# A change to a kernel

A Trainium2 kernel in raw Bass. Each change is traced through the code before it is run; then its result is given, and at the end why.

## The inputs

From the reference program:

~~~python
D_MODEL = 1024
BATCH = 1
SEQ = 512
DEPTH = 2
DEC_BATCH = 8
DEC_SEQ = 1
PAST_LEN = 4096
PAGE_SIZE = 128
D_MIX = 2 * D_MODEL
CONV_WIDTH = 4
CHUNK = 64
NORM_EPS = 1e-6
SSD_WIDTH = D_MIX // 2
SSD_HEAD_DIM = 64
SSD_HEADS = SSD_WIDTH // SSD_HEAD_DIM
SSD_GROUPS = 2
SSD_HPG = SSD_HEADS // SSD_GROUPS
SSD_STATE = 128
SSD_CONV_DIM = SSD_WIDTH + 2 * SSD_GROUPS * SSD_STATE
RET_WIDTH = D_MIX // 4
RET_HEADS = 4
RET_HEAD_DIM = RET_WIDTH // RET_HEADS
ROPE_BASE = 10000.0
LRU_WIDTH = D_MIX // 4
LRU_BLOCKS = 8
LRU_BLOCK_DIM = LRU_WIDTH // LRU_BLOCKS
LRU_C = 8.0
IN_WIDTH = SSD_WIDTH + SSD_CONV_DIM + SSD_HEADS + 4 * RET_WIDTH + 2 * LRU_WIDTH
PEER_KEYS = 128
PEER_EXPERTS = PEER_KEYS * PEER_KEYS
PEER_HEADS = 8
PEER_TOPK = 16
PEER_QUERY_DIM = 256
PEER_HALF = PEER_QUERY_DIM // 2
PEER_TOKEN_BLOCK = 256
kernel_name = 'hymba_ssd_retnet_rglru_peer_step'
~~~

The reference program's inputs, by name, type and shape:

~~~text
x_prompt: float32 [1, 512, 1024]
x_sample: float32 [8, 1, 1024]
state_ssd: float32 [2, 8, 16, 128, 64]
state_ssd_conv: float32 [2, 8, 3, 1536]
state_ret: float32 [2, 8, 4, 128, 128]
state_lru: float32 [2, 8, 512]
state_lru_conv: float32 [2, 8, 3, 512]
norm1_w: float32 [2, 1024]
w_in: float32 [2, 1024, 5648]
ssd_conv_w: float32 [2, 4, 1536]
ssd_conv_b: float32 [2, 1536]
ssd_dt_bias: float32 [2, 16]
ssd_a_log: float32 [2, 16]
ssd_d: float32 [2, 16]
ssd_norm_w: float32 [2, 1024]
lru_conv_w: float32 [2, 4, 512]
lru_conv_b: float32 [2, 512]
lru_wa: float32 [2, 8, 64, 64]
lru_ba: float32 [2, 512]
lru_wi: float32 [2, 8, 64, 64]
lru_bi: float32 [2, 512]
lru_lambda: float32 [2, 512]
w_out: float32 [2, 2048, 1024]
norm2_w: float32 [2, 1024]
peer_wq: float32 [2, 1024, 2048]
peer_keys: float32 [2, 8, 2, 128, 128]
peer_u: float32 [2, 16384, 1024]
peer_v: float32 [2, 16384, 1024]
final_norm_w: float32 [1024]
~~~

## The kernel

This version passes the check below. Parts that the changes do not touch are left out, as marked.

~~~python
from contextlib import ExitStack
import numpy as np
import concourse.bass as bass
from concourse import mybir
F32 = mybir.dt.float32
U32 = mybir.dt.uint32
ACT = mybir.ActivationFunctionType
ALU = mybir.AluOpType
AX = mybir.AxisListType
DEPTH, D, SEQ, NS = 2, 1024, 512, 8
T = SEQ + NS
HALF = T // 2
PAST = 4096
EPS = 1e-6
KT = D // 128
H_SSD, P_SSD, N_SSD = 16, 64, 128
H_RET, D_RET = 4, 128
KEYS, H_PEER, TOPK = 128, 8, 16
HC = 2 * H_PEER
SLOTS = H_PEER * TOPK
CH = 128
NCH = SEQ // CH
XBC, XR, KV, Q, Z, G, GATE = 0, 12, 16, 24, 28, 36, 40
NT = 44
Y_SSD, Y_RET, MIX = 16, 24, 28
UNITS = NT + 16 + 16
RING = 4
TILES_L = 1 + NT + 8 + 16
TT = T // 5
NB, BT = 13, T // 13
QUADS = BT // 4
GRP = 4
# ... lines 33 to 38 stand in the diff
CHEAD = 16
GAMMA_CH = [float((1.0 - 2.0 ** (-5 - h)) ** CH) for h in range(H_RET)]
GAMMA = [float(1.0 - 2.0 ** (-5 - h)) for h in range(H_RET)]
SCALE = D_RET ** -0.5
def decoder_step(nc, x, w, wdt, keys, u_tab, v_tab, cols, heads, cbuf, h0, wblk, s_ssd, s_ret, cst, gates, early,
                 y, o_ssd_p, o_ret_p, o_tail, o_cbuf, o_lru, o_ssd_s, o_ret_s):
    with ExitStack() as ctx:
# ... lines 46 to 49 left out
        xT = sb("xT", [128, KT, T])
        hT = sb("hT", [128, KT, T])
        ring = sb("ring", [128, RING, 8, 128])
        C = sb("C", [128, NCST])
        col = sb("col", [128, NCOL])
# ... lines 55 to 58 left out
        lru0 = sb("lru0", [128, 4, NS])
        lruo = sb("lruo", [128, 4, 1 + NS])
        blk = sb("blk", [128, 8, 128])
        wd = sb("wd", [128, 8, 16])
        eps = sb("eps", [128, 1])
        c8 = sb("c8", [128, 6, 4])
        nA = sb("nA", [H_SSD, 1])
        PN = NT * T
        AN = PN + 11312
        AR = sb("AR", [128, AN])
        P = AR[:, 0:PN].rearrange("p (i t) -> p i t", t=T)
        top = [PN]
        def take(shape):
            n = int(np.prod(shape))
            ap = AR[:, top[0]:top[0] + n]
            top[0] += n
            assert top[0] <= AN, (top[0], AN)
            if len(shape) == 2:
                ap = ap.rearrange("p (a b) -> p a b", b=shape[1])
            if len(shape) == 3:
                ap = ap.rearrange("p (a b c) -> p a b c", b=shape[1], c=shape[2])
            return ap
# ... lines 81 to 93 left out
        S = take((H_SSD, P_SSD))
        Sr = take((H_RET, D_RET))
        top[0] = PN
        rs = take((T,))
# ... lines 98 to 101 left out
        top[0] = PN
        RW = H_SSD * P_SSD + H_SSD + H_RET * D_RET
        tk_s = take((RW,))
        rm_s = take((RW,))
        st_s_t = [take((H_SSD, P_SSD)) for _ in range(2)]
        sr_s_t = [take((H_RET, D_RET)) for _ in range(2)]
        ab_s = take((H_SSD,))
        sdt = take((H_SSD,))
        rows_kept = take((4, T))
# ... lines 111 to 116 stand in the diff
        gijT = take((3, T))
        PEER = top[0]
        qT = take((HC, T))
        kT = take((HC, KEYS))
        qs = take((HC, TT))
        s_sb = take((HC, KEYS))
        s_top = take((HC, TOPK))
        i_u = take((HC, TOPK)).bitcast(U32)
        i_f = take((HC, TOPK))
        c_top = take((H_PEER, TOPK))
        sel = take((H_PEER, TOPK)).bitcast(U32)
        j_u = take((2, SLOTS)).bitcast(U32)
        j_f = take((2, SLOTS))
        gsum = take((2, H_PEER))
        gij = take((3, SLOTS))
        oh = take((SLOTS, TOPK))
# ... lines 133 to 140 stand in the diff
        W = [take((GRP, T)) for _ in range(2)]
        ga = [take((GRP, T)) for _ in range(2)]
        PS = ctx.enter_context(nc.psum_tensor("PS", [128, 8, 512], F32))
        ident, ones = C[:, K_ID:K_ID + 128], C[:, K_ONE:K_ONE + 128]
        iota = C[:, K_IOTA:K_IOTA + 128]
        def halves(bank):
            return PS[:, bank:bank + 2, 0:HALF]
        def two(ap):
            return ap.rearrange("p (h t) -> p h t", h=2)
        def hs(i):
            return slice(i * HALF, (i + 1) * HALF)
        ld_x, ld_small, ld_keys = sem("ld_x"), sem("ld_small"), sem("ld_keys")
        ld_w = [sem(f"ld_w{i}") for i in range(RING)]
        w_free, pj, pj_free = sem("w_free"), sem("pj"), sem("pj_free")
        w_half = sem("w_half")
        n_sq, n_ss, n_rt, n_h = sem("n_sq"), sem("n_ss"), sem("n_rt"), sem("n_h")
# ... lines 157 to 165 left out
        ck_y, ck_yr, ck_ye = sem("ck_y"), sem("ck_yr"), sem("ck_ye")
        ck_st, ck_S, st_p = sem("ck_st"), sem("ck_S"), sem("st_p")
        s_t, s_tk = sem("s_t"), sem("s_tk")
        s_rm, s_bc, s_new = sem("s_rm"), sem("s_bc"), sem("s_new")
        s_y, s_ye = sem("s_y"), sem("s_ye")
        ld_s, st_s = [sem("ld_s0"), sem("ld_s1")], [sem("st_s0"), sem("st_s1")]
        yn_y, yn_sq, yn_ss, yn_rt, yn_m = (sem(f"yn_{n}") for n in ("y", "sq", "ss", "rt", "m"))
        lr_p, lr_a, lr_t = sem("lr_p"), sem("lr_a"), sem("lr_t")
        lr_q, lr_r, lr_h = sem("lr_q"), sem("lr_r"), sem("lr_h")
        states_out, small_out = sem("states_out"), sem("small_out")
        x_mid, st_small = sem("x_mid"), sem("st_small")
        q_in, q_cp, q_s, q_sc = sem("q_in"), sem("q_cp"), sem("q_s"), sem("q_sc")
# ... lines 178 to 180 left out
        g_ab, g_mm, g_cp = sem("g_ab"), sem("g_mm"), sem("g_cp")
        g_out = [sem("g_out0"), sem("g_out1")]
        ld_u, ld_v, ld_g = ([sem(f"ld_{n}{i}") for i in range(2)] for n in "uvg")
        m_h, m_gelu, m_w, m_y, m_acc = (sem(f"m_{n}") for n in ("h", "gelu", "w", "y", "acc"))
# ... lines 185 to 187 left out
        v_seq, a_seq = sem("v_seq"), sem("a_seq")
        def apart(eng):
            eng.sem_inc(passed, 1)
        class Order:
# ... lines 192 to 198 left out
            def mark(self, ins):
                ins.then_inc(self.s, 1)
                self.n += 1
            def settle(self):
                self.eng.wait_ge(self.s, self.n)
                self.settled = self.n
# ... lines 205 to 218 stand in the diff
                sp.sem_inc(s, 1)
            with sp.Fori(0, DEPTH) as l:
                def load_unit(g, s):
                    sp.dma_start(ring[:, s, :, :], w[l, g * RING + s]).then_inc(ld_w[s], 16)
                G_IN, G_OUT, freed, tiles = NT // RING, 4, (NT + 16) * l, l * TILES_L + NT + 1
                with sp.Fori(0, G_IN) as g:
# ... lines 225 to 227 left out
                for g in range(G_OUT + 1):
                    for s in range(RING):
                        if g == 0:
                            sp.wait_ge(w_free, freed + NT + s + 1)
                        elif g % 2:
                            sp.wait_ge(w_half, l * KT + (g // 2) * RING + s + 1)
# ... lines 234 to 236 left out
                with sp.Fori(1, 4) as g:
                    for s in range(RING):
                        sp.wait_ge(w_free, freed + NT + g * RING + s + 1)
                        load_unit(g + G_IN + G_OUT, s)
                def load_u(j, n, b):
                    sp.wait_ge(m_h, n * GRP + H0 - GRP)
                    sp.dma_start(U[b], u_tab[l, j]).then_inc(ld_u[b], 16)
                def load_gates_v(j, n, b):
                    sp.wait_ge(m_w, n * GRP + W0 - GRP)
                    sp.dma_start(gt[b], gates[:, :, bass.ds(j * GRP * BT, GRP * BT)].rearrange("n p c -> p n c")).then_inc(ld_g[b], 16)
                    sp.wait_ge(m_y, n * KT + Y0 - KT)
# ... lines 248 to 251 left out
                with sp.Fori(0, EARLY // 2) as i:
                    for b in range(2):
                        for e in range(GRP):
                            sp.wait_ge(m_gelu, (n0 + i * 2 + b) * GRP + e + 1 + GE0)
# ... lines 256 to 270 left out
                with sp.Fori(0, EARLY // 2) as i:
                    for b in range(2):
                        n = n0 + NG - EARLY + i * 2 + b
                        sp.wait_ge(m_w, n * GRP + W0 - GRP)
                        sp.dma_start(ga[b].rearrange("p e t -> p (e t)"), early[i * 2 + b]).then_inc(ld_a[b], 16)
                        load_gates_v(i * 2 + b, n, b)
            sp.wait_ge(n_h, KT * (2 * DEPTH + 1))
            sp.dma_start(y, hT[:, :, :]).then_inc(st_y, 16)
            sp.wait_ge(st_y, 16)
        @block.gpsimd
        def _(pool):
            with pool.Fori(0, DEPTH) as l:
                pool.wait_ge(m_acc, l * NG * KT + ACC0)
                apart(pool)
                for dst, src in ((col[:, :], cols[l]), (head[:, :], heads[l]), (cb[:, :, :, :], cbuf[l]),
                                 (lru0[:, :, :], h0[l]), (blk[:, :, :], wblk[l]), (wd[:, :, :], wdt[l])):
                    pool.dma_start(dst, src).then_inc(ld_small, 16)
# ... lines 288 to 299 left out
                with pool.Fori(0, NCH) as c:
                    pool.wait_ge(ck_S, 7 * (l * NCH + c) + 1)
                    rows = hT[0:H_SSD, 0:4, 0:SEQ].rearrange("p i (c j) -> p i c j", j=CH)
                    pool.tensor_copy(crow[0:H_SSD, :, :], rows[:, :, c, :]).then_inc(ck_x, 1)
                pool.wait_ge(ck_S, 7 * NCH * (l + 1) + 1)
# ... lines 305 to 308 left out
                pool.sem_inc(states_out, 1)
# ... lines 310 to 313 left out
                pool.dma_start(o_lru[l], lruo[:, :, :]).then_inc(st_small, 16)
                pool.wait_ge(x_mid, KT * l + KT)
                apart(pool)
                pool.dma_start(kT, keys[l]).then_inc(ld_keys, 16)
                pool.wait_ge(st_small, 48 * l + 48)
# ... lines 319 to 325 stand in the diff
            pool.wait_ge(st_small, 48 * DEPTH)
# ... lines 327 to 336 stand in the diff
                for h in range(2):
                    for k in range(8):
                        last = mm(PS[:, 2 * b + h, 0:HALF], ring[:, s, k, :], src[:, k0 + k, hs(h)],
                                  start=(first and k == 0), stop=(final and k == 7), skip_group_check=True)
                return last
# ... lines 342 to 349 stand in the diff
                for h in range(2):
                    for k in range(KT):
                        last = mm(PS[0:H_SSD, 6 + h, 0:HALF], wd[:, k, :], hT[:, k, hs(h)], start=(k == 0), stop=(k == KT - 1))
                last.then_inc(pj, 1)
                def project(g, s):
                    pe.wait_ge(pj_free, tile0 + g * RING + s + 2)
                    unit(l, g, s, s % 2, 0, 8, hT).then_inc(pj, 1)
                with pe.Fori(0, 7) as g:
                    for s in range(RING):
                        project(g, s)
                for i in range(4):
                    project(7, i)
                    pe.wait_ge(raw, 28 * l + 28)
                    for j, t0 in enumerate((KV, Q)):
                        pe.wait_ge(rot_x, l * 8 + i * 2 + 1)
                        for h in range(2):
                            last = mm(PS[:, 4 + 2 * j + h, 0:HALF], C[:, K_PERM:K_PERM + 128],
                                      P[:, t0 + i, hs(h)], start=True, stop=True)
                        last.then_inc(rot_p, 1)
# ... lines 369 to 375 left out
                for i, r in enumerate((R_DT, R_CUM)):
                    last = pe.transpose(PS[0:NS, 7, i * H_SSD:(i + 1) * H_SSD], row(r)[:, SEQ:T], C[0:H_SSD, K_ID:K_ID + H_SSD])
                last.then_inc(s_t, 1)
                with pe.Fori(0, NS // RING) as i:
                    for s in range(RING):
# ... lines 381 to 384 left out
                        pe.wait_ge(s_ye, n + 1)
# ... lines 386 to 389 left out
                        mm(PS[:, 6, :], one, rm_s[0:NS, D + H_SSD:RW], start=True, stop=True).then_inc(s_bc, 1)
# ... lines 391 to 396 left out
                        for h in range(H_RET):
                            last = mm(PS[:, 7, H_SSD + 8 + h:H_SSD + 9 + h], sr_s_t[b][:, h, :], P[:, Q + h, cur],
                                      start=True, stop=True, skip_group_check=True)
                        last.then_inc(s_y, 1)
                for s in range(RING):
                    project(10, s)
                pe.wait_ge(pj_free, tile0 + 1 + NT + 2)
                pe.wait_ge(s_ye, NS * (l + 1) + 1)
                apart(pe)
                with pe.Fori(0, NCH) as c:
                    it = l * NCH + c
                    pe.wait_ge(ck_x, 3 * it + 3)
                    pe.wait_ge(ck_ye, 2 * it + 1)
                    pe.wait_ge(ck_S, 7 * it + 1)
# ... lines 411 to 418 left out
                    for i in range(2):
                        last = pe.transpose(PS[:, 7, i * H_SSD:(i + 1) * H_SSD], crow[0:H_SSD, R_DT + i, :], C[0:H_SSD, K_ID:K_ID + H_SSD])
                    last.then_inc(ck_t, 1)
                    for g in range(2):
                        mm(PS[:, 5, g * CH:(g + 1) * CH], xc[:, 8 + g, :], xc[:, 10 + g, :], start=True, stop=True)
                    for h in range(H_RET):
                        last = mm(PS[:, 6, h * CH:(h + 1) * CH], xc[:, 12 + h, :], xc[:, 20 + h, :], start=True, stop=True)
                    last.then_inc(ck_s, 1)
                    def decays(q):
# ... lines 428 to 438 left out
                        for r in range(4):
# ... lines 440 to 444 left out
                            last = mm(PS[:, cum, o], pick, crow[0:H_SSD, 0, :], start=True, stop=True)
                        last.then_inc(ck_seg, 1)
                    def outputs(q):
# ... lines 448 to 450 left out
                        for r in range(4):
# ... lines 452 to 455 left out
                            last = mm(o, S[:, h, :], ec[:, q % 2, r, :], start=False, stop=True, skip_group_check=True)
                        last.then_inc(ck_y, 1)
# ... lines 458 to 467 left out
                    for h in range(H_RET):
                        o = PS[:, 4, h * CH:(h + 1) * CH]
                        mm(o, vtok[:, h, :], mr[:, h, :], start=True, stop=False, skip_group_check=True)
                        last = mm(o, Sr[:, h, :], xc[:, 20 + h, :], start=False, stop=True, skip_group_check=True)
                    last.then_inc(ck_yr, 1)
                    pe.wait_ge(ck_sc, it + 1)
                    pe.wait_ge(ck_exp, 8 * it + 8)
                    for g in range(2):
                        mm(PS[:, (5, 2)[g], :], btok[:, g, :], vend[:, 8 * g:8 * g + 8, :], start=True, stop=True)
# ... lines 477 to 502 stand in the diff
                        unit(l, NT // RING + 2 * g, s, s, MIX, None, P, final=False).then_inc(w_half, 1)
                    pe.wait_ge(yn_m, 9 * l + 9)
# ... lines 505 to 512 stand in the diff
                    for s in range(RING):
                        pe.wait_ge(pj_free, tile0 + NT + 9 + g * RING + s + 1)
                        unit(l, NT // RING + 4 + g, s, s % 2, 0, 8, hT).then_inc(pj, 1)
                def scores(n, transposed):
                    pe.wait_ge(q_cp, n + 1)
                    pe.wait_ge(q_sc, n + 1)
                    pe.wait_ge(q_tr, transposed + 1)
                    for j in range(HC):
                        last = mm(PS[0:TT, 4 + j // 4, (j % 4) * KEYS:(j % 4 + 1) * KEYS], qs[:, j, :], kT[:, j, :], start=True, stop=True)
                    last.then_inc(q_s, 1)
                def product(n, b, e):
                    pe.wait_ge(m_gelu, n * GRP + e + GE0 - 1)
                    for h in range(2):
                        for k in range(KT):
                            last = mm(PS[:, 2 * (e % 2) + h, 0:HALF], U[b][:, k, e * 128:(e + 1) * 128],
                                      hT[:, k, hs(h)], start=(k == 0), stop=(k == KT - 1))
                    last.then_inc(m_h, 1)
                def products(n, b, loads):
                    pe.wait_ge(ld_u[b], 16 * loads)
                    for e in range(GRP):
                        product(n, b, e)
                def choice(t, more):
# ... lines 535 to 537 left out
                    for b in range(2):
                        products(l * NG + t * 2 + b, b, l * (NG // 2) + t + 1)
# ... lines 540 to 542 left out
                    for j in range(3):
                        last = pe.transpose(PS[:, 4, j * TT:(j + 1) * TT], gij[0:TT, j, :], C[0:TT, K_ID:K_ID + TT])
                    last.then_inc(q_tp, 1)
                pe.wait_ge(ld_keys, 16 * l + 16)
                pe.wait_ge(pj_free, tile0 + TILES_L + 2)
                scores(l * 5, l * 5)
                with pe.Fori(0, 4) as t:
                    choice(t, True)
                choice(4, False)
                def gate_quad(n, q):
# ... lines 553 to 559 stand in the diff
                    for b in range(2):
                        pe.wait_ge(ld_u[b], 16 * (l * (NG // 2) + i + 6))
                        for e in range(GRP):
                            product(l * NG + i * 2 + 10 + b, b, e)
                            for q in range(e * TILE_PAIR // GRP, (e + 1) * TILE_PAIR // GRP):
# ... lines 565 to 567 left out
                pe.wait_ge(g_cp, NB * QUADS * (l + 1) + 2)
                def results(n, b, loads):
                    pe.wait_ge(ld_v[b], 16 * loads)
                    pe.wait_ge(m_w, n * GRP + GRP + W0)
                    for d in range(KT):
                        pe.wait_ge(m_acc, n * KT + d + ACC0 - 1)
                        for h in range(2):
                            for e in range(GRP):
                                last = mm(PS[:, 4 + 2 * (d % 2) + h, 0:HALF], V[b][:, e, d * 128:(d + 1) * 128],
                                          W[b][:, e, hs(h)], start=(e == 0), stop=(e == GRP - 1))
                        last.then_inc(m_y, 1)
                u0, v0, ld0 = l * NG + EARLY, l * NG, l * (NG // 2)
                LATE = NG - EARLY
                products(u0, 0, ld0 + EARLY // 2 + 1)
                with pe.Fori(0, LATE // 2 - 1) as i:
                    products(u0 + i * 2 + 1, 1, ld0 + EARLY // 2 + i + 1)
                    results(v0 + i * 2, 0, ld0 + i + 1)
                    products(u0 + i * 2 + 2, 0, ld0 + EARLY // 2 + i + 2)
                    results(v0 + i * 2 + 1, 1, ld0 + i + 1)
                products(u0 + LATE - 1, 1, ld0 + NG // 2)
# ... lines 588 to 601 stand in the diff
            act.wait_ge(dt_q, 1)
# ... lines 603 to 610 stand in the diff
                    act.wait_ge(pj, tile0 + g * RING + s + 2)
                    own.then(A(two(P[:, g * RING + s, :]), halves(2 * (s % 2)), func))
                    act.sem_inc(pj_free, 1)
                    act.sem_inc(w_free, 1)
                    act.sem_inc(done, 1)
                def activate(g, s, func):
                    act.wait_ge(conv, 16 * l + g * RING + s + 1)
                    A(P[:, g * RING + s, :], cv[:, s % 2, :], func).then_inc(act_x, 1)
                def group_loop(a, b, func, done, post=None, post_func=None):
                    with act.Fori(a, b) as g:
                        own.restart()
                        for s in range(RING):
                            take_tile(g, s, func, done)
                            if post is not None:
                                activate(g - post, s, post_func)
                act.sem_inc(pj_free, 1)
                group_loop(0, 1, ACT.Copy, raw)
                act.wait_ge(dt_q, 2 * l + 2)
                A(row(5), row(5), ACT.Exp, scale=-1.0).then_inc(dt_e, 1)
                A(c8[:, 1, :], c8[:, 1, :], ACT.Exp, scale=-1.0).then_inc(dt_e, 1)
                A(nA[:, :], head[:, 1:2], ACT.Exp).then_inc(dt_e, 1)
                group_loop(1, 4, ACT.Copy, raw)
                act.wait_ge(dt_q, 2 * l + 3)
                A(row(R_TE)[:, 0:SEQ], row(R_TE)[:, 0:SEQ], ACT.Exp).then_inc(dt_e, 1)
                A(row(R_CUM)[:, SEQ:T], row(4)[:, SEQ:T], ACT.Exp).then_inc(dt_e, 1)
                group_loop(4, 7, ACT.Copy, raw, 4, ACT.Silu)
                group_loop(7, 8, ACT.Silu, mixin, 4, ACT.Copy)
                with act.Fori(0, NS // RING) as i:
                    own.restart()
                    for s in range(RING):
# ... lines 641 to 646 left out
                        A(P[:, Y_SSD:Y_SSD + 12, bass.ds(i * RING + s + SEQ, 1)], PS[:, 7, H_SSD:H_SSD + 12].unsqueeze(2), ACT.Copy).then_inc(s_ye, 1)
# ... lines 648 to 651 left out
                with act.Fori(0, NCH) as c:
                    it = l * NCH + c
                    Pc = P[:, :, 0:SEQ].rearrange("p i (c j) -> p i c j", j=CH)
                    act.wait_ge(ck_S, 7 * it + 1)
                    A(xc[:, 0:12, :], Pc[:, XBC:XBC + 12, c, :], ACT.Copy).then_inc(ck_x, 1)
                    act.wait_ge(ck_t, it + 1)
                    act.wait_ge(ck_st, it + 1)
                    A(btok.rearrange("p a b -> p (a b)"), PS[:, 2, 0:2 * CH], ACT.Copy).then_inc(ck_atok, 1)
                    A(vtok.rearrange("p a b -> p (a b)"), PS[:, 4, :], ACT.Copy).then_inc(ck_atok, 1)
                    act.wait_ge(ck_s, it + 1)
                    act.wait_ge(ck_m, 12 * it + 1)
                    A(sc.rearrange("p a b -> p (a b)"), PS[:, 5, 0:2 * CH], ACT.Copy).then_inc(ck_sc, 1)
                    for q in range(4):
                        act.wait_ge(ck_seg, 4 * it + q + 1)
                        if q >= 2:
                            act.wait_ge(ck_y, 4 * it + q - 1)
                            act.wait_ge(ck_m, 12 * it + 3 * (q - 1) + 1)
                        A(dec[:, q % 2, :, :].rearrange("p a b -> p (a b)"), PS[:, 7 - q % 2, :], ACT.Exp).then_inc(ck_exp, 1)
                        A(ec[:, q % 2, :, :].rearrange("p a b -> p (a b)"), PS[:, 2 + q % 2, :], ACT.Exp).then_inc(ck_exp, 1)
                    act.wait_ge(ck_y, 4 * it + 4)
# ... lines 672 to 701 stand in the diff
                with act.Fori(0, 4) as g:
                    own.restart()
                    for s in range(RING):
                        act.wait_ge(pj, tile0 + NT + 9 + g * RING + s + 1)
                        own.then(A(two(qT[:, g * RING + s, :]), halves(2 * (s % 2)), ACT.Copy))
                        act.sem_inc(pj_free, 1)
                        act.sem_inc(w_free, 1)
                        act.sem_inc(q_in, 1)
                def early_gelu(j, e):
                    n = l * NG + j
                    act.wait_ge(m_h, n * GRP + e + 1 + H0)
                    act.wait_ge(a_out[e % 2], 16 * (2 * (l * EARLY + j) + e // 2) + 1)
                    A(two(gh[:, e % 2, :]), halves(2 * (e % 2)), ACT.Gelu).then_inc(m_gelu, 1)
                def take_scores(n):
                    act.wait_ge(q_s, n + 1 + 1)
                    A(s_sb[0:TT, :, :].rearrange("p a b -> p (a b)"), PS[0:TT, 4:8, :].rearrange("p a b -> p (a b)"), ACT.Copy).then_inc(q_sc, 1)
                def choice(t, more):
                    n = l * 5 + t
                    for e in range(GRP):
# ... lines 721 to 725 left out
                        early_gelu(t * 2 + 1, e)
                    act.wait_ge(q_sm, n + 1)
                    A(gij[0:TT, 0, :], gij[0:TT, 0, :], ACT.Exp).then_inc(q_ex, 1)
                    for e in range(2, GRP):
                        early_gelu(t * 2 + 1, e)
# ... lines 731 to 742 stand in the diff
                def store_gates(n, blk_i, b):
                    act.wait_ge(g_cp, n + 2)
                    act.dma_start(gates[blk_i], stage[b].rearrange("p k t -> p (k t)")).then_inc(g_out[b], 16)
                with act.Fori(0, NB // 4) as i:
                    for b in range(2):
                        n = l * NB * QUADS + (i * 2 + b) * TILE_PAIR
                        for e in range(GRP):
                            early_gelu(i * 2 + 10 + b, e)
                            for q in range(e * TILE_PAIR // GRP, (e + 1) * TILE_PAIR // GRP):
# ... lines 752 to 765 left out
                    apart(act)
                    act.wait_ge(a_out[b], 16 * 2 * EARLY * (l + 1) + 1)
                    apart(act)
                with act.Fori(0, NG - EARLY) as i:
                    for e in range(GRP):
# ... lines 771 to 778 stand in the diff
        def _(dve):
            own = Order(dve, v_seq)
            ts, tt, stt = dve.tensor_scalar, dve.tensor_tensor, dve.scalar_tensor_tensor
            def norm(m, w_col):
                dve.wait_ge(n_rt, m + 1)
                own.then(dve.reciprocal(rs, rs))
                for k in range(KT):
                    stt(hT[:, k, :], xT[:, k, :], w_col[:, k:k + 1], rs, ALU.mult, ALU.mult).then_inc(n_h, 1)
            def log1p_of(e, s, w, acc):
                own.then(ts(s, e, 2.0, None, ALU.add))
                own.then(dve.reciprocal(s, s))
                own.then(tt(s, e, s, ALU.mult))
                own.then(tt(w, s, s, ALU.mult))
                own.then(ts(acc, w, 1.0 / 17, None, ALU.mult))
                for k in (15, 13, 11, 9, 7, 5, 3):
                    own.then(stt(acc, acc, 1.0 / k, w, ALU.add, ALU.mult))
                own.then(stt(acc, acc, 1.0, s, ALU.add, ALU.mult))
            dve.memset(eps[:, :], EPS).then_inc(dt_q, 1)
            dve.wait_ge(ld_x, 32)
            with dve.Fori(0, DEPTH) as l:
                own.restart()
                tile0 = l * TILES_L
# ... lines 801 to 813 left out
                dve.sem_inc(dt_q, 1)
# ... lines 815 to 831 left out
                dve.sem_inc(dt_q, 1)
                dve.wait_ge(dt_e, 5 * l + 5)
                tt(row(R_TE)[:, 0:SEQ], row(R_TE)[:, 0:SEQ], row(R_DT)[:, 0:SEQ], ALU.mult).then_inc(dt_r, 1)
                cw = col[:, C_CW:C_CW + 64].rearrange("p (i k) -> p i k", k=4)
                with dve.Fori(0, 4) as g:
                    own.restart()
                    for s in range(RING):
# ... lines 839 to 852 left out
                        dve.sem_inc(conv, 1)
# ... lines 854 to 856 left out
                with dve.Fori(0, 4) as i:
                    own.restart()
                    for j, t0 in enumerate((KV, Q)):
# ... lines 860 to 863 left out
                        tt(X, X, rt[:, j, :], ALU.add).then_inc(rot_x, 1)
# ... lines 865 to 871 left out
                with dve.Fori(0, NS // 2) as i:
                    for b in range(2):
# ... lines 874 to 878 left out
                        ts(rm_s[0:NS, :], tk_s[0:NS, :], C[0:NS, bass.ds(i * 2 + b + K_ID, 1)], None, ALU.mult).then_inc(s_rm, 1)
# ... lines 880 to 891 left out
                        dve.sem_inc(s_new, 1)
                own.restart()
                dve.wait_ge(pj, tile0 + 1 + NT)
# ... lines 895 to 901 left out
                dve.sem_inc(ck_0, 1)
                dve.wait_ge(rot_x, 8 * l + 8 + 1)
                apart(dve)
                with dve.Fori(0, NCH) as c:
# ... lines 906 to 913 left out
                    dve.sem_inc(ck_tok, 1)
                    tt(vdt, X, bc(tok[:, 0, :], P_SSD), ALU.mult).then_inc(ck_tok, 1)
                    tt(vend, X, bc(tok[:, 1, :], P_SSD), ALU.mult).then_inc(ck_tok, 1)
                    tt(kend, PS[:, 3, :].rearrange("p (h j) -> p h j", j=CH), bc(C[:, K_TE:K_TE + 4], CH), ALU.mult).then_inc(ck_tok, 1)
# ... lines 918 to 923 left out
                    for q in range(4):
# ... lines 925 to 928 left out
                        tt(dec[:, q % 2, :, :], dec[:, q % 2, :, :], sc[:, g:g + 1, :].to_broadcast([128, 4, CH]), ALU.mult).then_inc(ck_m, 1)
                        tt(ec[:, q % 2, :, :], ec[:, q % 2, :, :], xc[:, 10 + g:11 + g, :].to_broadcast([128, 4, CH]), ALU.mult).then_inc(ck_m, 1)
                    dve.wait_ge(ck_st, it + 1 + 1)
                    own.then(tt(S, S, bc(cd, P_SSD), ALU.mult))
                    for g in range(2):
                        tt(S[:, 8 * g:8 * g + 8, :], S[:, 8 * g:8 * g + 8, :],
                           PS[:, (5, 2)[g], :].rearrange("p (h q) -> p h q", q=P_SSD), ALU.add).then_inc(ck_S, 1)
                    for h in range(H_RET):
                        stt(Sr[:, h, :], Sr[:, h, :], GAMMA_CH[h], PS[:, 3, h * CH:(h + 1) * CH], ALU.mult, ALU.add).then_inc(ck_S, 1)
                    dve.wait_ge(ck_S, 7 * it + 6 + 1)
                    dve.sem_inc(ck_S, 1)
                own.restart()
                dve.wait_ge(s_ye, NS * (l + 1) + 1)
                dve.wait_ge(ck_ye, 2 * NCH * (l + 1) + 1)
                dve.wait_ge(mixin, 16 * (l + 1))
# ... lines 944 to 972 stand in the diff
                dve.sem_inc(lr_h, 1)
                own.restart()
                with dve.Fori(0, 2) as g:
                    own.restart()
                    for m in range(RING):
                        dve.wait_ge(pj, tile0 + NT + 1 + g * RING + m + 1)
                        X = two(xT[:, g * RING + m, :])
                        own.then(tt(X, X, halves(2 * m), ALU.add))
                        dve.sem_inc(x_mid, 1)
                        dve.sem_inc(pj_free, 1)
                own.restart()
                norm(2 * l + 1, col[:, C_N2:C_N2 + 8])
                with dve.Fori(0, 5) as t:
                    own.restart()
                    n = l * 5 + t
                    R = slice(0, TT)
# ... lines 989 to 1004 left out
                    dve.sem_inc(q_free, 1)
# ... lines 1006 to 1009 left out
                    own.then(tt(c4, pair[:, :, 0, :].unsqueeze(3).to_broadcast(shape), pair[:, :, 1, :].unsqueeze(2).to_broadcast(shape), ALU.add))
                    top16(cand, H_PEER, c_top, sel)
                    sel1 = sel[R].rearrange("p h k -> p (h k)")
                    own.mark(ts(j_u[R, 0, :], sel1, 4, None, ALU.logical_shift_right))
                    own.mark(ts(j_u[R, 1, :], sel1, 15, None, ALU.bitwise_and))
                    dve.wait_ge(q_tp, n + 1)
                    own.then(tt(gij[R, 0, :].rearrange("p (h k) -> p h k", k=TOPK), c_top[R],
                                c_top[R, :, 0:1].to_broadcast([TT, H_PEER, TOPK]), ALU.subtract))
                    dve.sem_inc(q_sm, 1)
                    own.then(dve.tensor_copy(j_f[R], j_u[R]))
                    for side in range(2):
                        own.then(tt(oh[R], C[R, K_IOTA:K_IOTA + TOPK].unsqueeze(1).to_broadcast([TT, SLOTS, TOPK]),
                                    j_f[R, side, :].unsqueeze(2).to_broadcast([TT, SLOTS, TOPK]), ALU.is_equal))
                        oh4 = oh[R].rearrange("p (h k) j -> p h k j", k=TOPK)
                        own.then(tt(oh4, oh4, i_f[R].rearrange("p (h c) j -> p h c j", c=2)[:, :, side, :].unsqueeze(2).to_broadcast(shape), ALU.mult))
                        own.then(dve.tensor_reduce(gij[R, 1 + side, :].unsqueeze(2), oh[R], AX.X, ALU.add))
                    dve.wait_ge(q_ex, n + 1)
                    g3 = gij[R, 0, :].rearrange("p (h k) -> p h k", k=TOPK)
                    own.then(dve.tensor_reduce(gsum[R, 0, :].unsqueeze(2), g3, AX.X, ALU.add))
                    own.then(dve.reciprocal(gsum[R, 1, :], gsum[R, 0, :]))
# ... lines 1030 to 1040 stand in the diff
                    dve.wait_ge(ld_g[b], 16 * loads)
                    if early_loads is not None:
                        dve.wait_ge(ld_a[b], 16 * early_loads)
                    dve.wait_ge(m_y, n * KT + Y0 - KT)
                    for e in range(GRP):
                        if early_loads is None:
                            dve.wait_ge(m_gelu, (n + EARLY) * GRP + e + 1 + GE0)
                        g = gh[:, e % 2, :] if early_loads is None else ga[b][:, e, :]
                        tt(W[b][:, e, :].rearrange("p (n c) -> p n c", c=BT), g.rearrange("p (n c) -> p n c", c=BT),
                           gt[b][:, :, e * BT:(e + 1) * BT], ALU.mult).then_inc(m_w, 1)
                def adding(n):
                    for d in range(KT):
                        dve.wait_ge(m_y, n * KT + d + 1 + Y0)
                        X = two(xT[:, d, :])
                        tt(X, X, halves(4 + 2 * (d % 2)), ALU.add).then_inc(m_acc, 1)
                n0, ld0 = l * NG, l * (NG // 2)
                LATE = NG - EARLY
                gating(n0, 0, ld0 + 1)
                with dve.Fori(0, LATE // 2 - 1) as i:
# ... lines 1060 to 1071 left out
                dve.wait_ge(m_acc, KT * NG * (l + 1) + ACC0)
            own.restart()
            norm(2 * DEPTH, C[:, K_FW:K_FW + 8])
def kernel(**inputs):
# ... lines 1076 to 1105 left out
    blk = np.zeros((DEPTH, 128, 8, 128), np.float32)
# ... lines 1107 to 1150 left out
~~~

## The check

Each version is built for the chip and then run in the instruction-level simulator with its race detector on. The run must end, and the outputs must be finite and agree with the reference within bounds. A version can fail by a data race, a semaphore race, a deadlock, NaN or inf, wrong values, a read of memory that it has not written, or a refusal by the build. The simulator fills memory that was never written with NaN and refuses most reads of bytes that still belong to an earlier tile.

## Change 1, to the kernel above

~~~diff
--- before.py
+++ after.py
@@ -33,6 +33,7 @@
 NG = KEYS // GRP
 EARLY = NG // 2
 TILE_PAIR = 2 * (BT // 4)
+AB = BT
 C_N1, C_N2, C_CW, C_CB, C_D, C_NW, C_BA, C_BI, C_LAM, NCOL = 0, 8, 16, 80, 96, 104, 112, 116, 120, 124
 K_COS, K_SIN, K_PERM, K_ID, K_MASK, K_DM, K_GAM, K_TE, K_IOTA, K_ONE, K_FW, NCST = np.cumsum(
     [0, T, T, 128, 128, 128, 4 * CH, 4 * CH, 4, 128, 128, 8]).tolist()
@@ -111,6 +112,8 @@
         R_CUM, R_NCUM, R_DT, R_TE = range(4)
         def row(i):
             return (rows_kept[0:H_SSD, i, :] if i < 4 else rows_tmp[0:H_SSD, i - 4, :])
+        top[0] = PN + T
+        rr, la, lt = (take((4, T)) for _ in range(3))
         top[0] = 0
         U = [take((8, GRP * 128)) for _ in range(2)]
         gh = take((2, T))
@@ -133,8 +136,8 @@
         cand = take((H_PEER, TOPK * TOPK))
         top[0] = PEER
         stage = [take((KEYS, BT)) for _ in range(2)]
-        Ah = take((8, 128))
-        Bh = take((8, 128))
+        Ah = take((AB, 128))
+        Bh = take((AB, 128))
         top[0] = PEER
         V = [take((GRP, D)) for _ in range(2)]
         gt = [take((NB, GRP * BT)) for _ in range(2)]
@@ -205,14 +208,14 @@
             def then(self, ins):
                 self.mark(ins)
                 self.settle()
-        H0, W0, Y0, GE0, ACC0 = 2 * GRP, 2 * GRP, 2 * KT, 2, 2
+        H0, W0, Y0, GE0, ACC0, G0 = 2 * GRP, 2 * GRP, 2 * KT, 2, KT, AB // 4
         block = ctx.enter_context(nc.Block())
         @block.sync
         def _(sp):
             sp.dma_start(C[:, :], cst).then_inc(ld_x, 16)
             sp.dma_start(xT[:, :, :], x).then_inc(ld_x, 16)
             for s, n in ((w_free, RING), (pj_free, 2), (m_h, H0), (m_w, W0), (m_y, Y0), (m_gelu, GE0), (m_acc, ACC0),
-                         (g_mm, 2), (g_cp, 2)):
+                         (g_mm, G0), (g_cp, 2)):
                 sp.sem_inc(s, n)
             for s in (small_out, states_out, ck_S, ck_ye, ck_st, ck_m, s_new, s_ye, s_bc, act_x, rot_x, q_s, q_sc, q_g, q_tp, q_tr,
                       *st_s, *g_out, *a_out):
@@ -319,7 +322,7 @@
                 pool.sem_inc(small_out, 1)
                 pool.wait_ge(q_in, HC * l + HC)
                 apart(pool)
-                with pool.Fori(0, 5) as t:
+                with pool.Fori(1, 5) as t:
                     pool.wait_ge(q_s, l * 5 + t + 1)
                     pool.tensor_copy(qs, qT.rearrange("p h (t c) -> p h t c", c=TT)[:, :, t, :]).then_inc(q_cp, 1)
             pool.wait_ge(st_p, 32 * DEPTH)
@@ -327,10 +330,11 @@
         @block.tensor
         def _(pe):
             mm = pe.matmul
-            def sums(src, n_tiles, bank):
-                for h in range(2):
-                    for k in range(n_tiles):
-                        last = mm(PS[:, bank + h, 0:HALF], ones, src[:, k, hs(h)], start=(k == 0), stop=(k == n_tiles - 1))
+            def sums(src, bank, done, base):
+                for k in range(KT):
+                    pe.wait_ge(done, base + k + 1)
+                    for h in range(2):
+                        last = mm(PS[:, bank + h, 0:HALF], ones, src[:, k, hs(h)], start=(k == 0), stop=(k == KT - 1))
                 return last
             def unit(l, g, s, b, k0, k1, src, first=True, final=True):
                 pe.wait_ge(ld_w[s], (l * (UNITS // RING) + g) * 16 + 16)
@@ -342,8 +346,7 @@
             pe.wait_ge(ld_x, 32)
             with pe.Fori(0, DEPTH) as l:
                 tile0 = l * TILES_L
-                pe.wait_ge(n_sq, 2 * l + 1)
-                sums(hT, KT, 4).then_inc(n_ss, 1)
+                sums(hT, 4, n_sq, 2 * l * KT).then_inc(n_ss, 1)
                 pe.wait_ge(n_h, (2 * l + 1) * KT)
                 pe.wait_ge(ld_small, 96 * l + 96)
                 pe.wait_ge(pj_free, tile0 + 1)
@@ -477,26 +480,24 @@
                     for h in range(H_RET):
                         last = mm(PS[:, 3, h * CH:(h + 1) * CH], kend[:, h, :], vtok[:, h, :], start=True, stop=True)
                     last.then_inc(ck_st, 1)
-                pe.wait_ge(yn_sq, 2 * l + 1)
-                sums(hT, KT, 0).then_inc(yn_ss, 1)
-                pe.wait_ge(yn_sq, 2 * l + 2)
+                pe.wait_ge(ck_ye, 2 * NCH * (l + 1) + 1)
+                pe.wait_ge(ck_S, 7 * NCH * (l + 1) + 1)
+                for n in range(8):
+                    i, j = n // 2, n % 2
+                    if n >= 2:
+                        pe.wait_ge(lr_a, 8 * l + n - 1)
+                    for h in range(2):
+                        last = mm(PS[:, 2 * j + h, 0:HALF], blk[:, 4 * j + i, :], P[:, XR + i, hs(h)], start=True, stop=True)
+                    last.then_inc(lr_p, 1)
+                pe.wait_ge(yn_sq, 9 * l + 1)
+                pe.wait_ge(lr_a, 8 * l + 8)
                 for h in range(H_RET):
-                    mm(PS[:, 2 + h, :], ones, hT[:, h, 0:SEQ], start=True, stop=True)
+                    mm(PS[:, h, :], ones, P[:, 8 + h, 0:SEQ], start=True, stop=True)
                 for h in range(H_RET):
-                    last = mm(PS[:, 6, h * NS:(h + 1) * NS], ones, hT[:, h, SEQ:T], start=True, stop=True)
+                    last = mm(PS[:, 6, h * NS:(h + 1) * NS], ones, P[:, 8 + h, SEQ:T], start=True, stop=True)
                 last.then_inc(yn_ss, 1)
-                pe.wait_ge(yn_rt, 3 * l + 3)
-                for i in range(4):
-                    for j in range(2):
-                        n = 2 * i + j
-                        if n >= 4:
-                            pe.wait_ge(lr_a, 8 * l + n - 3)
-                        for h in range(2):
-                            last = mm(PS[:, 2 * (n % 4) + h, 0:HALF], blk[:, 4 * j + i, :], P[:, XR + i, hs(h)],
-                                      start=True, stop=True)
-                        last.then_inc(lr_p, 1)
+                sums(P, 4, yn_sq, 9 * l + 1).then_inc(yn_ss, 1)
                 with pe.Fori(0, 2) as g:
-                    pe.wait_ge(lr_a, 8 * l + 8)
                     pe.wait_ge(yn_m, 9 * l + 8)
                     for s in range(RING):
                         pe.wait_ge(pj_free, tile0 + NT + g * RING + s)
@@ -505,8 +506,7 @@
                     pe.wait_ge(lr_h, 3 * l + 3)
                     for s in range(RING):
                         unit(l, NT // RING + 2 * g + 1, s, s, MIX + 8, None, P, first=False).then_inc(pj, 1)
-                pe.wait_ge(n_sq, 2 * l + 2)
-                sums(hT, KT, 4).then_inc(n_ss, 1)
+                sums(hT, 4, n_sq, (2 * l + 1) * KT).then_inc(n_ss, 1)
                 pe.wait_ge(n_h, (2 * l + 2) * KT)
                 apart(pe)
                 with pe.Fori(0, 4) as g:
@@ -553,7 +553,7 @@
                     pe.wait_ge(g_cp, n + q + 1)
                     pe.wait_ge(g_ab, (n + q) * 8 + 8)
                     for r in range(4):
-                        s = (4 * q + r) % 8
+                        s = (4 * q + r) % AB
                         last = mm(PS[:, 5 + q % 2, r * KEYS:(r + 1) * KEYS], Bh[:, s, :], Ah[:, s, :], start=True, stop=True)
                     last.then_inc(g_mm, 1)
                 with pe.Fori(0, NB // 4) as i:
@@ -588,14 +588,15 @@
                 with pe.Fori(0, EARLY // 2 + 1) as i:
                     for b in range(2):
                         results(v0 + LATE - 2 + i * 2 + b, b, ld0 + LATE // 2 + i)
-            pe.wait_ge(n_sq, 2 * DEPTH + 1)
-            sums(hT, KT, 4).then_inc(n_ss, 1)
+            sums(hT, 4, n_sq, 2 * DEPTH * KT).then_inc(n_ss, 1)
         @block.scalar
         def _(act):
             A = act.activation
             own = Order(act, a_seq)
-            def norm(m):
-                A(hT[:, :, :], xT[:, :, :], ACT.Square).then_inc(n_sq, 1)
+            def norm(m, ready, base):
+                for k in range(KT):
+                    act.wait_ge(ready, base + k + 1)
+                    A(hT[:, k, :], xT[:, k, :], ACT.Square).then_inc(n_sq, 1)
                 act.wait_ge(n_ss, m + 1)
                 A(two(rs), halves(4), ACT.Sqrt, bias=eps[:, 0:1], scale=1.0 / D).then_inc(n_rt, 1)
             act.wait_ge(ld_x, 32)
@@ -603,8 +604,7 @@
             with act.Fori(0, DEPTH) as l:
                 own.restart()
                 tile0 = l * TILES_L
-                act.wait_ge(m_acc, l * NG * KT + ACC0)
-                norm(2 * l)
+                norm(2 * l, m_acc, l * NG * KT + ACC0 - KT)
                 act.wait_ge(pj, tile0 + 1)
                 A(two(dtr[0:H_SSD, :]), PS[0:H_SSD, 6:8, 0:HALF], ACT.Copy).then_inc(dt_raw, 1)
                 def take_tile(g, s, func, done):
@@ -672,30 +672,30 @@
                     A(Pc[:, Y_SSD:Y_SSD + 8, c, :], PS[:, 0:2, :].rearrange("p b (i j) -> p (b i) j", j=CH), ACT.Copy).then_inc(ck_ye, 1)
                     act.wait_ge(ck_yr, it + 1)
                     A(Pc[:, Y_RET:Y_RET + 4, c, :], PS[:, 4, :].rearrange("p (i j) -> p i j", j=CH), ACT.Copy).then_inc(ck_ye, 1)
-                act.wait_ge(yn_y, l + 1)
-                A(hT[:, :, :], P[:, Y_SSD:Y_SSD + 8, :], ACT.Square).then_inc(yn_sq, 1)
+                for n in range(8):
+                    i, j = n // 2, n % 2
+                    act.wait_ge(lr_p, 8 * l + n + 1)
+                    A(two(hT[:, 4 * j + i, :]), halves(2 * j), ACT.Sigmoid,
+                      bias=col[:, (C_BA, C_BI)[j] + i:(C_BA, C_BI)[j] + i + 1]).then_inc(lr_a, 1)
+                act.wait_ge(ck_ye, 2 * NCH * (l + 1) + 1)
+                act.wait_ge(s_ye, NS * (l + 1) + 1)
+                A(P[:, 8:12, :], P[:, Y_RET:Y_RET + 4, :], ACT.Square).then_inc(yn_sq, 1)
+                for k in range(8):
+                    act.wait_ge(yn_y, 8 * l + k + 1)
+                    A(P[:, k, :], P[:, Y_SSD + k, :], ACT.Square).then_inc(yn_sq, 1)
                 act.wait_ge(yn_ss, 2 * l + 1)
-                A(two(rs), halves(0), ACT.Sqrt, bias=eps[:, 0:1], scale=1.0 / D).then_inc(yn_rt, 1)
-                A(hT[:, 0:4, :], P[:, Y_RET:Y_RET + 4, :], ACT.Square).then_inc(yn_sq, 1)
+                A(rr[:, :, 0:SEQ], PS[:, 0:4, :], ACT.Sqrt, bias=eps[:, 0:1], scale=1.0 / D_RET).then_inc(yn_rt, 1)
+                A(rr[:, :, SEQ:T], PS[:, 6, 0:4 * NS].rearrange("p (h s) -> p h s", s=NS), ACT.Sqrt,
+                  bias=eps[:, 0:1], scale=1.0 / D_RET).then_inc(yn_rt, 1)
                 act.wait_ge(yn_ss, 2 * l + 2)
-                A(P[:, 0:4, 0:SEQ], PS[:, 2:6, :], ACT.Sqrt, bias=eps[:, 0:1], scale=1.0 / D_RET).then_inc(yn_rt, 1)
-                A(P[:, 0:4, SEQ:T], PS[:, 6, 0:4 * NS].rearrange("p (h s) -> p h s", s=NS), ACT.Sqrt,
-                  bias=eps[:, 0:1], scale=1.0 / D_RET).then_inc(yn_rt, 1)
-                for i in range(4):
-                    for j in range(2):
-                        n = 2 * i + j
-                        act.wait_ge(lr_p, 8 * l + n + 1)
-                        b = 2 * (n % 4)
-                        A(two(hT[:, 4 * j + i, :]), halves(b), ACT.Sigmoid,
-                          bias=col[:, (C_BA, C_BI)[j] + i:(C_BA, C_BI)[j] + i + 1]).then_inc(lr_a, 1)
+                A(two(rs), halves(4), ACT.Sqrt, bias=eps[:, 0:1], scale=1.0 / D).then_inc(yn_rt, 1)
                 act.wait_ge(lr_a, 8 * l + 8)
                 for i in range(4):
-                    A(P[:, 4 + i, :], hT[:, i, :], ACT.Exp, scale=c8[:, 4, i:i + 1]).then_inc(lr_t, 1)
-                    A(P[:, 8 + i, :], hT[:, i, :], ACT.Tanh, scale=c8[:, 5, i:i + 1]).then_inc(lr_t, 1)
+                    A(la[:, i, :], hT[:, i, :], ACT.Exp, scale=c8[:, 4, i:i + 1]).then_inc(lr_t, 1)
+                    A(lt[:, i, :], hT[:, i, :], ACT.Tanh, scale=c8[:, 5, i:i + 1]).then_inc(lr_t, 1)
                 act.wait_ge(lr_q, l + 1)
-                A(P[:, 8:12, :], P[:, 8:12, :], ACT.Sqrt).then_inc(lr_r, 1)
-                act.wait_ge(x_mid, KT * l + KT)
-                norm(2 * l + 1)
+                A(lt, lt, ACT.Sqrt).then_inc(lr_r, 1)
+                norm(2 * l + 1, x_mid, KT * l)
                 for b in range(2):
                     act.wait_ge(st_s[b], 32 * (NS // 2) * (l + 1) + 1)
                 apart(act)
@@ -731,12 +731,14 @@
                     act.wait_ge(q_tp, n + 1 + 1)
                     o = gijT[:, :, 4 * TT:T] if not more else gijT.rearrange("p a (t c) -> p a t c", c=TT)[:, :, t, :]
                     A(o, PS[:, 4, 0:3 * TT].rearrange("p (a c) -> p a c", a=3), ACT.Copy).then_inc(q_tr, 1)
+                act.wait_ge(q_in, HC * (l + 1))
+                A(qs, qT[:, :, 0:TT], ACT.Copy).then_inc(q_cp, 1)
                 take_scores(l * 5)
                 with act.Fori(0, 4) as t:
                     choice(t, True)
                 choice(4, False)
                 def gate_quad(n, q, b):
-                    act.wait_ge(g_mm, n + q + 1 + 2)
+                    act.wait_ge(g_mm, n + q + 1 + G0)
                     o = 4 * (q % QUADS)
                     A(stage[b][:, :, o:o + 4].rearrange("p k t -> p t k"),
                       PS[:, 5 + q % 2, :].rearrange("p (t k) -> p t k", k=KEYS), ACT.Copy).then_inc(g_cp, 1)
@@ -771,8 +773,7 @@
                         act.wait_ge(m_h, (l * NG + EARLY + i) * GRP + e + 1 + H0)
                         act.wait_ge(m_w, (l * NG + i) * GRP + e + W0 - 1)
                         A(two(gh[:, e % 2, :]), halves(2 * (e % 2)), ACT.Gelu).then_inc(m_gelu, 1)
-            act.wait_ge(m_acc, DEPTH * NG * KT + ACC0)
-            norm(2 * DEPTH)
+            norm(2 * DEPTH, m_acc, DEPTH * NG * KT + ACC0 - KT)
             for b in range(2):
                 act.wait_ge(st_s[b], 32 * DEPTH * (NS // 2) + 1)
         @block.vector
@@ -944,29 +945,30 @@
                 for i in range(8):
                     own.mark(stt(P[:, Y_SSD + i, :], P[:, XBC + i, :], col[:, C_D + i:C_D + i + 1], P[:, Y_SSD + i, :], ALU.mult, ALU.add))
                 own.settle()
-                own.then(tt(P[:, Y_SSD:Y_SSD + 8, :], P[:, Y_SSD:Y_SSD + 8, :], P[:, Z:Z + 8, :], ALU.mult))
-                dve.sem_inc(yn_y, 1)
-                dve.wait_ge(yn_rt, 3 * l + 1)
+                for i in range(8):
+                    tt(P[:, Y_SSD + i, :], P[:, Y_SSD + i, :], P[:, Z + i, :], ALU.mult).then_inc(yn_y, 1)
+                dve.wait_ge(lr_a, 8 * l + 8)
+                own.mark(tt(hT[:, 4:8, :], hT[:, 4:8, :], P[:, XR:XR + 4, :], ALU.mult))
+                dve.wait_ge(yn_rt, 3 * l + 3)
                 own.then(dve.reciprocal(rs, rs))
+                dve.wait_ge(yn_y, 8 * l + 8)
                 for i in range(8):
                     stt(P[:, Z + i, :], P[:, Y_SSD + i, :], col[:, C_NW + i:C_NW + i + 1], rs, ALU.mult, ALU.mult).then_inc(yn_m, 1)
-                dve.wait_ge(yn_rt, 3 * l + 3)
-                own.then(dve.reciprocal(P[:, 0:4, :], P[:, 0:4, :]))
-                own.then(tt(P[:, Y_RET:Y_RET + 4, :], P[:, Y_RET:Y_RET + 4, :], P[:, 0:4, :], ALU.mult))
+                flat = lambda ap: ap.rearrange("p a b -> p (a b)")
+                dve.wait_ge(lr_t, 8 * l + 8)
+                own.then(ts(hT[:, 0:4, :], lt, 1.0, None, ALU.add))
+                own.then(dve.reciprocal(hT[:, 0:4, :], hT[:, 0:4, :]))
+                own.then(stt(flat(lt), flat(lt), 2.0, flat(hT[:, 0:4, :]), ALU.mult, ALU.mult))
+                dve.sem_inc(lr_q, 1)
+                own.then(dve.reciprocal(rr, rr))
+                own.then(tt(P[:, Y_RET:Y_RET + 4, :], P[:, Y_RET:Y_RET + 4, :], rr, ALU.mult))
                 tt(P[:, G:G + 4, :], P[:, Y_RET:Y_RET + 4, :], P[:, G:G + 4, :], ALU.mult).then_inc(yn_m, 1)
-                dve.wait_ge(lr_t, 8 * l + 8)
-                own.then(ts(hT[:, 0:4, :], P[:, 8:12, :], 1.0, None, ALU.add))
-                own.then(dve.reciprocal(hT[:, 0:4, :], hT[:, 0:4, :]))
-                own.then(stt(P[:, 8:12, :].rearrange("p a b -> p (a b)"), P[:, 8:12, :].rearrange("p a b -> p (a b)"), 2.0,
-                             hT[:, 0:4, :].rearrange("p a b -> p (a b)"), ALU.mult, ALU.mult))
-                dve.sem_inc(lr_q, 1)
-                own.then(tt(hT[:, 4:8, :], hT[:, 4:8, :], P[:, XR:XR + 4, :], ALU.mult))
                 dve.wait_ge(lr_r, l + 1)
-                own.then(tt(P[:, 8:12, :], P[:, 8:12, :], hT[:, 4:8, :], ALU.mult))
+                own.then(tt(lt, lt, hT[:, 4:8, :], ALU.mult))
                 for i in range(4):
-                    own.mark(dve.tensor_tensor_scan(hT[:, i, 0:SEQ], P[:, 4 + i, 0:SEQ], P[:, 8 + i, 0:SEQ], 0.0, ALU.mult, ALU.add))
-                own.then(tt(hT[:, 0:4, SEQ:T], P[:, 4:8, SEQ:T], lru0[:, :, :], ALU.mult))
-                own.then(tt(hT[:, 0:4, SEQ:T], hT[:, 0:4, SEQ:T], P[:, 8:12, SEQ:T], ALU.add))
+                    own.mark(dve.tensor_tensor_scan(hT[:, i, 0:SEQ], la[:, i, 0:SEQ], lt[:, i, 0:SEQ], 0.0, ALU.mult, ALU.add))
+                own.then(tt(hT[:, 0:4, SEQ:T], la[:, :, SEQ:T], lru0[:, :, :], ALU.mult))
+                own.then(tt(hT[:, 0:4, SEQ:T], hT[:, 0:4, SEQ:T], lt[:, :, SEQ:T], ALU.add))
                 dve.tensor_copy(lruo[:, :, :], hT[:, 0:4, SEQ - 1:T]).then_inc(lr_h, 1)
                 tt(P[:, GATE:GATE + 4, :], hT[:, 0:4, :], P[:, GATE:GATE + 4, :], ALU.mult).then_inc(lr_h, 1)
                 dve.wait_ge(lr_h, 3 * l + 2)
@@ -1030,11 +1032,11 @@
                     tt(g3, g3, gsum[R, 1, :].unsqueeze(2).to_broadcast([TT, H_PEER, TOPK]), ALU.mult).then_inc(q_g, 1)
                 dve.wait_ge(q_tr, 5 * l + 5 + 1)
                 own.restart()
-                with dve.Fori(0, T // 8) as i:
-                    for s in range(8):
+                with dve.Fori(0, T // AB) as i:
+                    for s in range(AB):
                         if s % 4 == 0:
-                            dve.wait_ge(g_mm, (l * (T // 8) + i) * 2 + s // 4 + 1)
-                        t = bass.ds(i * 8 + s, 1)
+                            dve.wait_ge(g_mm, (l * (T // AB) + i) * (AB // 4) + s // 4 + 1)
+                        t = bass.ds(i * AB + s, 1)
                         ts(Ah[:, s, :], iota, gijT[:, 1, t], gijT[:, 0, t], ALU.is_equal, ALU.mult).then_inc(g_ab, 1)
                         ts(Bh[:, s, :], iota, gijT[:, 2, t], None, ALU.is_equal).then_inc(g_ab, 1)
                 def gating(n, b, loads, early_loads=None):
~~~

### Trace

1. The diff, in order.
- `AB = BT` (40); `rr, la, lt` of (4, T) taken at PN+T; `Ah`, `Bh` grow from 8 to 40 slots.
- `ACC0` goes from 2 to KT = 8; `G0 = AB // 4` = 10 seeds `g_mm`.
- Pool's `qs` copies run t = 1..4; ACT copies t = 0.
- `sums` waits per tile on a semaphore and loses `n_tiles`.
- PE: the `n_sq` norms become per-tile; the LRU products move ahead of the y-norm sums, in banks 0-3; y sums go to banks 4-5 and retention sums to banks 0-3 and 6.
- `gate_quad` indexes modulo AB.
- ACT: `norm` squares tile by tile, behind `m_acc` or `x_mid`; y squares go to P[0:8] and retention squares to P[8:12].
- DVE: `yn_y` per tile, LRU in `la`/`lt`, gate loop of T // AB = 13 trips.

2. Space. PN = 44*520 = 22880 and AN = 34192. U ends at 8192, gh at 9232, gijT at 10792 = PEER. stage adds 10240 (21032), Ah 5120 (26152), Bh 5120 (31272), below 34192. `rr, la, lt` occupy 23400..29640. Both fit, with 2920 words, 11680 bytes, left above Bh.

3. Who else owns the bytes of Ah and Bh? They now cover qs, s_sb, oh, cand, gij. DVE writes them after `dve.wait_ge(q_tr, 5 * l + 5 + 1)`, the ACT copy of the last transposes, which follow `q_g` and all selection work. W and ga also overlap them. The first W write waits on `ld_g`; that load reads every gates block, so it depends on stores after all `g_cp`. The SP lines that order the load are left out, but gt[0] already overlapped Ah's first 32 words (21032..21064). Nothing printed fails here.

4. Gate counts. Seed 10. DVE trip i, slot group j waits for `i*10 + j + 1` in layer 0. Trip 0, j = 0 waits for 1 and passes on the seed. Trip 1, j = 0 waits for 11, the completion of quad 0, which read slots 0-3. Trip 12, j = 9 waits for 130, the completion of quad 119, which read slots 36-39. PE takes `(4*q+r) % 40`; each call starts at a multiple of 10 quads, so slots agree. ACT waits `n + q + 1 + G0`, its own quad. The counts hold.

5. `qs`: `q_cp` is raised by ACT for t = 0 and by Pool for t = 1..4. Pool at t = 1 waits `q_s` for l*5+2; the seed is 1, so the first scores must have finished, and these need ACT's `q_cp`. The two increments are ordered.

6. LRU and y norm. PE waits for the last `ck_ye` and `ck_S`, so banks 0-3 are drained before the products. Product n = 2 waits for `lr_a` 8l+1, n = 7 for 8l+6: each reuses the bank pair written by product n-2. Retention sums wait for `lr_a` 8l+8. Banks 4 and 5 were last read under `ck_ye` and `ck_S`. `yn_sq` reaches 9 per layer: 1 for retention, then 9l+2..9l+9 in `sums`. P[0:8] is overwritten by ACT after `yn_y`, which follows `own.settle()` on the DVE reads of XBC. `lt`: tanh under `lr_t`, DVE under `lr_q`, Sqrt under `lr_r`. rr is drained into DVE behind `yn_rt` 3l+3 before `yn_m` lets the output units reuse the banks. This stretch closes, chunk scratch lines being left out apart.

7. The middle norm. Output units: `unit(l, NT // RING + 2 * g, s, s, ...)` puts unit s in banks 2s and 2s+1, so s = 2 is in banks 4 and 5. DVE drains with `tt(X, X, halves(2 * m), ALU.add)`, then `x_mid` and `pj_free`. After the g = 1 second halves, PE issues `sums(hT, 4, n_sq, (2 * l + 1) * KT)` directly; its old guard `pe.wait_ge(n_sq, 2 * l + 2)` came only after all eight `x_mid`.

8. Does the new per-tile wait protect banks 4 and 5? For l = 0, k = 0 needs `n_sq` ≥ 9. ACT raises that after `x_mid` ≥ 1, tile 0 only. The `pj_free` waits of g = 1 order the g = 0 drains before the units that reuse those banks. The g = 1, s = 2 drain is tile 6, raising `x_mid` to 7. Its only wait is on `pj`; no `pj_free` wait for it stands between the last unit and `sums`. So PE may write banks 4 and 5 with k = 0, `start=True`, while DVE is still to read tile 6 there. The k = 1..5 products need only `x_mid` up to 6, so they too are unordered with that read. Only k = 6, needing `x_mid` 7, is ordered behind it. PE's in-order completion orders the two PE writes, not the DVE read between them.

9. Could another path supply the order? `n_h` is awaited after `sums`; `lr_h` and `yn_m` are earlier; `x_mid` reaches PE only through the tile's `n_sq`. None covers tile 6. The Trainium skill's PSUM page says that a TensorE write and a VectorE read in one bank and quadrant at once collide and that the hardware does not arbitrate; if the write merely comes first, the product of tile 6 is lost.

10. The layer-start norm has the same shape. With ACC0 = 8, the wait after layer 0 is `m_acc` ≥ 256 + k + 1, tile k of the last group (8 + 31*8 + k + 1), so the count is right. But `results` puts d = 6 in banks 4 and 5, and d = 7 waits for n*8 + 14, adds through d = 5 only. `sums` k = 0 needs only 257, the add of d = 0. The add of d = 6 is again unordered with `sums` writing banks 4 and 5. The final norm repeats this. For l = 0 the seed 8 satisfies the start waits, so the middle norm of the first layer meets the fault earliest.

11. Deadlock check: PE's LRU products need chunk results and, from n = 2, ACT's sigmoid of product n-2; ACT's sigmoids need the products; ACT's y squares need DVE's `yn_y`, which comes before DVE's `lr_a` wait. No cycle appears in the printed lines.

12. Weighing. Space, seeds, gate slots, `q_cp` and the LRU move hold on the printed lines. Overlapping the norm with the residual adds leaves PE's `sums` in banks 4 and 5 unordered with DVE's read of output tile 6, and with the d = 6 adds later. That missing order exists on every schedule, even where timing happens to give the right numbers. The forecast is a data race report, first at the middle norm of layer 0.

Verdict before the run: it fails with a data race (chance of passing: 6 in 100).

### Result

The version failed with a data race.

~~~text
PsumBankConflict: PSUM bank conflict (core 0): PE WRITE(PS) and the earlier DVE READ(PS) both use PSUM bank 4, partitions 0-31, and nothing orders them: the earlier instruction is DVE instruction #487 and engine PE is only synchronized with DVE instructions through #484.
Prior Instruction I-6924 : DVE TensorTensor out=[dt.float32@xT_set:R[DVE_tmp_6931][[4160, 128], [1, 520]]] in=[dt.float32@xT_set:R[DVE_tmp_6931][[4160, 128], [1, 520]], dt.float32@PS_set+2048:[[4096, 128], [512, 2], [1, 260]]] op=AluOpType.add  update:S[v_seq]++1
Current Instruction I-2213 :  PE Matmult wait:S[n_sq]>=R[PE_tmp_2210] out=[dt.float32@PS_set+2048:[[4096, 128], [1, 260]]] in=[dt.float32@hT_set:[[4160, 128], [1, 260]], dt.float32@C_set+2580:[[2716, 128], [1, 128]]] start_tensor_calc=True stop_tensor_calc=False tile_size=(128, 128) tile_position=(0, 0) 
~~~

## Trying a fix

Steps 7, 8 and 10 found this. DVE #487 adds from `PS_set+2048`, bank 4: tile 6, `halves(4)`. I-2213 is the `k == 0`, `start=True` product of the middle `sums`, whose `n_sq` wait covers tile 0. All three bank-4 norm sums must first wait for seven squares, hence tile 6.

~~~diff
--- before.py
+++ after.py
@@ -347,4 +347,5 @@
             with pe.Fori(0, DEPTH) as l:
                 tile0 = l * TILES_L
+                pe.wait_ge(n_sq, 2 * l * KT + KT - 1)
                 sums(hT, 4, n_sq, 2 * l * KT).then_inc(n_ss, 1)
                 pe.wait_ge(n_h, (2 * l + 1) * KT)
@@ -507,4 +508,5 @@
                     for s in range(RING):
                         unit(l, NT // RING + 2 * g + 1, s, s, MIX + 8, None, P, first=False).then_inc(pj, 1)
+                pe.wait_ge(n_sq, (2 * l + 1) * KT + KT - 1)
                 sums(hT, 4, n_sq, (2 * l + 1) * KT).then_inc(n_ss, 1)
                 pe.wait_ge(n_h, (2 * l + 2) * KT)
@@ -589,4 +591,5 @@
                     for b in range(2):
                         results(v0 + LATE - 2 + i * 2 + b, b, ld0 + LATE // 2 + i)
+            pe.wait_ge(n_sq, 2 * DEPTH * KT + KT - 1)
             sums(hT, 4, n_sq, 2 * DEPTH * KT).then_inc(n_ss, 1)
         @block.scalar
~~~

The seventh square follows `x_mid` of tile 6, or `m_acc` of d = 6 at the other norms, so DVE has read banks 4 and 5 before PE writes them. ACT raises `n_sq` without needing PE's sums, so no cycle arises, and squares still follow the adds tile by tile. No space or seed changes. The remaining risk is a fault hidden later, in the 40-slot gate stage or its overlays, where the loads' waits are not printed. Chance of passing: 83 in 100.

The patched version passed the check.

The run confirms that the order missing at the middle norm is now supplied; the patched version was not run on a chip. The patch cures the fault. It gives up starting products k = 0 to 5 before the seventh square. The waits at the layer-start and final norms were not tested alone. The forecast's "the loads' waits are not printed" is too broad: `load_gates_v` shows waits on `m_w` and `m_y`. The count of three bank-4 norm sums leaves out the y-norm call on `yn_sq`, which also writes banks 4 and 5; on the printed lines it needs no added wait, because PE has already waited for the last `ck_ye` and `ck_S`.

## Why change 1 failed

A wait counted per tile orders PE only behind the work of the tiles counted, while a PSUM write must be ordered behind every earlier access by another engine to the same bank and quadrant. The message reports that order as missing. Before the change, one Square behind all eight `x_mid`, or all of `m_acc`, covered every residual add. By the skill page on PSUM that step 9 names, a chip could be harmed too (not run).

The trace in hindsight. The trace's forecast was right; steps 7 and 8 decided it. Step 8 is false in "Only k = 6, needing `x_mid` 7, is ordered": k = 7, needing 8, is ordered too. Step 6 misplaces one read: DVE reads `rr` after the eight `yn_m` that admit the output units, and the banks are freed by ACT's Sqrt under `yn_rt` 3l+3, so its ordering still holds.

Step 10's second fault holds in the code: at n = 31, d = 7 waits for 262, adds through d = 5, while k = 0 needs 257. No run shows it alone; the patched version waits there for seven squares too.

Steps 3 and 6 rested partly on left-out lines. Neither checks `la` and `lt` against `st_s_t`, which they overlap, or `rr` against `tk_s` and `rm_s`, which it overlaps. The passing run settles gate counts and `q_cp` for the simulator only.

To carry over. When one wait for all tiles becomes a wait per tile, recount what the first tile's wait still guarantees about other engines' earlier accesses to whatever the consumer writes; in PSUM, count every access in the same bank and quadrant.
